# A change to a kernel

A Trainium2 kernel in Tile for eight cores. Each change is traced through the code before it is run; then its result is given, and at the end why.

## The inputs

From the reference program:

~~~python
D_MODEL = 2048
BATCH = 1
SEQ = 256
DEPTH = 1
DEC_BATCH = 1
DEC_SEQ = 256
PAST_LEN = 128
HEAD_DIM = 128
NA_HEADS = 8
GQA_Q_HEADS = 8
GQA_KV_HEADS = 2
GRID_W = 64
NA_ROWS_MAX = 8
NA_COLS = 16
NA_QCOL_BLOCK = 16
NA_KCOL_BLOCK = NA_QCOL_BLOCK + NA_COLS
Q_BLOCK = 128
ROPE_THETA = 10000.0
PLE_DIM = 256
D_FF = -(-8 * D_MODEL // (3 * 256)) * 256
RMS_EPS = 1e-6
NEG_INF = -1e30
NA_WIDTH = NA_HEADS * HEAD_DIM
GQA_Q_WIDTH = GQA_Q_HEADS * HEAD_DIM
GQA_KV_WIDTH = GQA_KV_HEADS * HEAD_DIM
IN_COLS = 3 * NA_WIDTH + GQA_Q_WIDTH + 2 * GQA_KV_WIDTH + 2 * D_MODEL
kernel_name = "hybrid_natten_gqa_sandwich_encoder"
_drawn_inputs = setup_float32
def setup_float32(seed: int = 0) -> dict:
    key = jax.random.key(0)
    ks = jax.random.split(key, 24)
    f32 = jnp.float32
    def w(k, shape, fan_in):
        return jax.random.normal(k, shape, f32) * fan_in ** -0.5
    def gain(k, shape):
        return 1.0 + 0.1 * jax.random.normal(k, shape, f32)
    return {
        "x_prompt": jax.random.normal(ks[0], (BATCH, SEQ, D_MODEL), f32),
        "x_sample": jax.random.normal(ks[1], (DEC_BATCH, DEC_SEQ, D_MODEL), f32),
        "p_prompt": jax.random.normal(ks[2], (DEPTH, BATCH, SEQ, PLE_DIM), f32),
        "p_sample": jax.random.normal(ks[3], (DEPTH, DEC_BATCH, DEC_SEQ, PLE_DIM), f32),
        "g_pre_mix": gain(ks[4], (DEPTH, D_MODEL)),
        "w_in": w(ks[5], (DEPTH, D_MODEL, IN_COLS), D_MODEL),
        "rpb": 0.1 * jax.random.normal(ks[6], (DEPTH, NA_HEADS, 2 * NA_ROWS_MAX - 1, 2 * NA_COLS - 1), f32),
        "g_q": gain(ks[7], (DEPTH, HEAD_DIM)),
        "g_k": gain(ks[8], (DEPTH, HEAD_DIM)),
        "w_branch_a": w(ks[9], (DEPTH, NA_WIDTH, D_MODEL), NA_WIDTH),
        "w_branch_b": w(ks[10], (DEPTH, GQA_Q_WIDTH, D_MODEL), GQA_Q_WIDTH),
        "w_out": w(ks[11], (DEPTH, D_MODEL, D_MODEL), D_MODEL),
        "g_post_mix": gain(ks[12], (DEPTH, D_MODEL)),
        "g_pre_ffn": gain(ks[13], (DEPTH, D_MODEL)),
        "w_ffn_in": w(ks[14], (DEPTH, D_MODEL, 2 * D_FF), D_MODEL),
        "w_ffn_out": w(ks[15], (DEPTH, D_FF, D_MODEL), D_FF),
        "g_post_ffn": gain(ks[16], (DEPTH, D_MODEL)),
        "w_ple": w(ks[17], (DEPTH, PLE_DIM, D_MODEL), PLE_DIM),
        "w_ple_gate": w(ks[18], (DEPTH, D_MODEL, D_MODEL), D_MODEL),
        "g_ple": gain(ks[19], (DEPTH, D_MODEL)),
    }
def setup_float32(seed=0):
    import zlib
    import numpy as np
    out = dict(_drawn_inputs(seed))
    spreads = {}
    factors = {}
    for name, (base, spread) in spreads.items():
        noise = np.random.default_rng([zlib.crc32(name.encode()), seed]).standard_normal(out[name].shape)
        drawn = base * np.exp(spread * noise) if base else spread * noise
        out[name] = __import__('jax').numpy.asarray(drawn.astype(out[name].dtype))
    for name, factor in factors.items():
        out[name] = (out[name] * factor).astype(out[name].dtype)
    return out
def setup_inputs():
    return {k: jnp.asarray(v).astype(jnp.bfloat16) for k, v in setup_float32(0).items()}
~~~

## The kernel

This version passes the check below. Parts that the changes do not touch are left out, as marked.

~~~python
import math
from contextlib import ExitStack, contextmanager
import ml_dtypes
import numpy as np
from concourse import mybir
import concourse.bass as bass
A = mybir.AluOpType
F = mybir.ActivationFunctionType
AX = mybir.AxisListType
BF = mybir.dt.bfloat16
F32 = mybir.dt.float32
G = [list(range(8))]
D = 2048
EPS = 1e-6
SCALE = 1.0 / math.sqrt(128.0)
def input_shard_spec():
    c = ("core_a", "core_b", "hbm")
    spec = {n: (None, None, c) for n in ("w_branch_a", "w_branch_b", "w_out", "w_ffn_out", "w_ple", "w_ple_gate")}
    for n in ("g_post_mix", "g_post_ffn", "g_ple"):
        spec[n] = (None, c)
    return spec
def rope_tables():
    t = np.arange(256)
    inv = 10000.0 ** (-np.arange(0, 64, 2, dtype=np.float32) / 64.0)
    cos, sin = [], []
    for pos in (t // 64, t % 64):
        ang = pos.astype(np.float32)[:, None] * inv[None, :]
        cos += [np.cos(ang), np.cos(ang)]
        sin += [-np.sin(ang), np.sin(ang)]
    return np.concatenate(cos + sin, axis=1).astype(np.float32)
def na_mask():
    qc = (np.arange(128) % 64)[:, None]
    kc = np.arange(64)[None, :]
    cs = np.clip(qc - 8, 0, 48)
    return np.where((kc >= cs) & (kc < cs + 16), 0.0, -1e30).astype(np.float32)
def kernel(tc, ins, outs):
    nc = tc.nc
    pid = nc.partition_id()
    V, S, P, T = nc.vector, nc.scalar, nc.gpsimd, nc.tensor
    SYNC = mybir.DependencyInfo(mybir.DependencyClass.Sync, mybir.DependencyReason.DATA)
# ... lines 41 to 49 left out
    with (
        tc.sbuf_pool(name="wp", bufs=1) as wp,
        tc.sbuf_pool(name="cp", bufs=1) as cp,
        tc.tile_pool(name="dr", bufs=1, space=bass.MemoryType.DRAM) as dr,
# ... lines 54 to 56 left out
        tc.psum_pool(name="pst", bufs=1) as pst,
    ):
        es = ExitStack()
        tp = ep = es.enter_context(tc.sbuf_pool(name="ep", bufs=2))
        def last_send():
            return next(i for i in reversed(nc.cur_bb.bb.instructions)
                        if i.engine == mybir.EngineType.Pool and "Broadcast" in type(i).__name__)
        def hold(stream):
            tc.hold_ready_signals(G, last_send(), stream=stream)
        def mm():
            return pmm.tile([128, 2, 256], F32, name="mm")
        chain = []
        def wload(out, in_, depth=4, after=None):
            i = nc.sync.dma_start(out=out, in_=in_)
            if len(chain) >= depth:
                tc.add_manual_dep(i.ins, chain[-depth].ins.name, SYNC, reason="throttle")
            if after is not None:
                tc.add_manual_dep(i.ins, after.ins.name, SYNC, reason="throttle")
            chain.append(i)
        es2 = ExitStack()
        es2.enter_context(tc.manual_schedule(engines={mybir.EngineType.PE, mybir.EngineType.DVE, mybir.EngineType.Activation}))
        idb = cp.tile([128, 128], BF, name="idb")
        P.dma_start(out=idb[:], in_=c_idb[:, :])
        grow = cp.tile([32, 128], BF, name="grow")
        S.dma_start(out=grow[0:16, :], in_=ins["g_pre_mix"][0].rearrange("(k p) -> k p", p=128))
        S.dma_start(out=grow[16:32, :], in_=ins["g_pre_ffn"][0].rearrange("(k p) -> k p", p=128))
        grow2 = cp.tile([4, 128], BF, name="grow2")
        P.dma_start(out=grow2[0:2, :], in_=ins["g_post_mix"][0].rearrange("(k p) -> k p", p=128))
        P.dma_start(out=grow2[2:4, :], in_=ins["g_post_ffn"][0].rearrange("(k p) -> k p", p=128))
        z = ep.tile([7, 128], BF, name="z", bufs=1)
        V.memset(z[:], 0.0)
        def bc_load(name, src, n):
            t = cp.tile([128, n], BF, name=name)
            a = src[0:1, :]
            P.dma_start(out=t[:], in_=bass.AP(a.tensor, a.offset, [[0, 128], [1, n]]))
            return t
        xin = (ins["x_prompt"][0], ins["x_sample"][0])
        xT = wp.tile([128, 16, 512], BF, name="xT")
        xsq = [wp.tile([128, 16, 256], BF, name=f"xsq{s}", tag="ag", bufs=3) for s in range(2)]
        def xload(s, t):
            i = nc.sync.dma_start_transpose(out=xT[:, :, (2 * s + t) * 128:(2 * s + t + 1) * 128],
                                            in_=xin[s][t * 128:(t + 1) * 128, :])
            chain.append(i)
        wi = ins["w_in"][0]
        def wsl(c0, n):
            return wi[:, bass.ds(c0, n)].rearrange("(k p) n -> p k n", p=128)
        wqkv = wp.tile([128, 16, 768], BF, name="wqkv", tag="wq_fa")
        c1 = wp.tile([128, 16384], BF, name="c1", tag="c1")
        wg = c1[:, 0:8192].rearrange("p (k n) -> p k n", k=16)
        xgT = c1[:, 8192:16384].rearrange("p (k n) -> p k n", k=16)
        kvh = pid // 4
        quart = pid % 4
        xload(0, 0)
        S.dma_start(out=wg[:, 0:8, 0:256], in_=wsl(pid * 256 + 4608, 256)[:, 0:8, :])
        xload(0, 1)
        xload(1, 0)
        xload(1, 1)
        for k in range(0, 16, 8):
            wload(wqkv[:, k:k + 8, 512:768], wsl(kvh * 256 + 4096, 256)[:, k:k + 8, :], 3)
        cb = ep.tile([128, 512], F32, name="cb", bufs=1)
        rope = cb[:].rearrange("p (t f) -> p t f", t=2)
        qcols = ((0, pid * 128), (128, pid * 128 + 1024), (256, pid * 128 + 2048), (384, pid * 128 + 3072))
        for i, k in ((0, 0), (0, 8), (1, 0), (1, 8), (2, 0), (3, 0), (2, 8), (3, 8)):
                dst, c0 = qcols[i]
                wload(wqkv[:, k:k + 8, dst:dst + 128], wsl(c0, 128)[:, k:k + 8, :], 3)
        wload(cb[:], c_big[:, 192:704], 3)
        ptok = ep.tile([128, 4, 256], BF, name="ptok", bufs=1)
        for k in range(0, 16, 4):
            if k == 0:
                for s, n in enumerate(("p_prompt", "p_sample")):
                    wload(ptok[:, 2 * s:2 * s + 2, :], ins[n][0, 0].rearrange("(t p) f -> p t f", p=128), 5)
            wload(wg[:, k:k + 4, 256:512], wsl(pid * 256 + 6656, 256)[:, k:k + 4, :], 5 if k < 8 else 3)
        wpl = wp.tile([128, 2, 256], BF, name="wpl")
        gple = cp.tile([128, 256], BF, name="gple")
        gpa = ins["g_ple"][0:1, :]
        wload(gple[:], bass.AP(gpa.tensor, gpa.offset, [[0, 128], [1, 256]]), 4)
        wload(wpl[:], ins["w_ple"][0].rearrange("(k p) n -> p k n", p=128), 5)
        r1 = wp.tile([128, 32, 256], BF, name="r1", tag="r1")
        wba, wo = r1[:, 0:16, :], r1[:, 16:32, :]
        for i, n in enumerate(("w_branch_a", "w_branch_b")):
            wr = ins[n][0].rearrange("(k p) n -> p k n", p=128)
            for k in range(0, 8, 4):
                wload(wba[:, 8 * i + k:8 * i + k + 4, :], wr[:, k:k + 4, :], 3 if i else 5)
        wf = wp.tile([128, 16, 1408], BF, name="wf")
        wfi = ins["w_ffn_in"][0]
        def wf_load(dst, c0, n, k, nk, depth=3, after=None):
            wload(wf[:, k:k + nk, dst:dst + n],
                  wfi[k * 128:(k + nk) * 128, bass.ds(pid * 704 + c0, n)].rearrange("(k p) n -> p k n", p=128), depth, after)
        wor = ins["w_out"][0].rearrange("(k p) n -> p k n", p=128)
        for k in range(0, 16, 4):
            wload(wo[:, k:k + 4, :], wor[:, k:k + 4, :], 3)
        for k in range(0, 12, 4):
            wf_load(0, 0, 256, k, 4)
            wf_load(768, 5632, 256, k, 4)
        def wf_load2(k0, k1, depth, after=None):
            for k in range(k0, k1, 2):
                wf_load(256, 256, 256, k, 2, depth, after)
                wf_load(1024, 5632 + 256, 256, k, 2, depth, after)
        c2 = wp.tile([128, 16384], BF, name="c2", tag="c1")
        wpg = c2[:, 11264:15360].rearrange("p (k n) -> p k n", k=16)
        fB = c2[:, 0:11264].rearrange("p (k n) -> p k n", k=44)
        wpgr = ins["w_ple_gate"][0].rearrange("(k p) n -> p k n", p=128)
        wfo = wp.tile([128, 44, 256], BF, name="wfo", tag="r1")
        def wfo_load(after):
            wfov = ins["w_ffn_out"][0].rearrange("(r f) n -> r f n", f=704)
            for j in range(5):
                for h in range(2):
                    wload(wfo[:, j * 8 + 4 * h:j * 8 + 4 * h + 4, :],
                          wfov[4 * h:4 * h + 4, j * 128:(j + 1) * 128, :].rearrange("r p n -> p r n"), 2, after)
            wrest = wfov[:, 640:704, :].rearrange("(m two) p n -> two p m n", two=2)
            for h in range(2):
                wload(wfo[64 * h:64 * h + 64, 40:44, :], wrest[h], 2, after)
            for k in range(0, 16, 4):
                wload(wpg[:, k:k + 4, :], wpgr[:, k:k + 4, :], 2)
        ones = cp.tile([128, 1], BF, name="ones")
        V.memset(ones[:], 1.0)
        mh = cp.tile([128, 2], F32, name="mh")
        P.memset(mh[:], -0.5)
        gT = cp.tile([128, 36], F32, name="gT")
        gTb = cp.tile([128, 16], BF, name="gTb")
        gpm = cp.tile([128, 2], F32, name="gpm")
        warm = ep.tile([128, 256], BF, name="warm", tag="gtmp")
        V.memset(warm[:], 1.0)
        pw = pst.tile([128, 256], F32, name="st")
        for _ in range(17):
            T.matmul(pw[:], warm[:, 0:128], warm[:], start=True, stop=True)
        pg = ptr.tile([128, 1024], BF, name="tr")
        T.transpose(pg[:, 0:32], grow[:], idb[0:32, 0:32])
        for _ in range(10):
            T.matmul(pw[:], warm[:, 0:128], warm[:], start=True, stop=True)
        V.tensor_copy(gTb[:], pg[:, 0:16])
        V.tensor_copy(gT[:, 0:32], pg[:, 0:32])
        def post_gains():
            pg = ptr.tile([128, 1024], BF, name="tr")
            T.transpose(pg[:, 0:4], grow2[:], idb[0:4, 0:4])
            V.tensor_copy(gT[:, 32:36], pg[:, 0:4])
            V.tensor_scalar(out=gpm[:], in0=gT[:, 32:34], scalar1=0.5, scalar2=None, op0=A.mult)
        def rstd(dst, ss, n, scale):
            m = tp.tile([128, 2], F32, name="rs_m")
            V.tensor_scalar(out=m[:, 0:n], in0=ss, scalar1=scale, scalar2=EPS, op0=A.mult, op1=A.add)
            return P.tensor_tensor(out=dst, in0=m[:, 0:n], in1=mh[:, 0:n], op=A.pow)
        rs0 = cp.tile([128, 4], F32, name="rs0")
        rb0 = [None, None]
        def tsl(s, t):
            return slice((2 * s + t) * 128, (2 * s + t + 1) * 128)
        def x_sq(s, t, h):
            return S.activation(out=xsq[s][:, h * 8:h * 8 + 8, t * 128:(t + 1) * 128], in_=xT[:, h * 8:h * 8 + 8, tsl(s, t)], func=F.Square)
        def x_g(s, t, es=None):
            for h in range(2):
                i = (es or (V, V))[h].tensor_tensor(out=xgT[:, h * 8:h * 8 + 8, tsl(s, t)], in0=xT[:, h * 8:h * 8 + 8, tsl(s, t)],
                                in1=gTb[:, h * 8:h * 8 + 8].rearrange("p (k o) -> p k o", o=1).to_broadcast([128, 8, 128]),
                                op=A.mult)
            return i
        pss = [None, None]
        def x_ss(s, t):
            if t == 0:
                pss[s] = ptr.tile([128, 512], F32, name="tr")
            for k in range(16):
                T.matmul(pss[s][:, t:t + 1], xsq[s][:, k, t * 128:(t + 1) * 128], ones[:], start=(k == 0), stop=(k == 15))
        def x_rs(s):
            return rstd(rs0[:, 2 * s:2 * s + 2], pss[s][:, 0:2], 2, 1.0 / D)
        rsb = ep.tile([128, 4], BF, name="rsb", bufs=1)
        def rb_cp(s):
            V.tensor_copy(rsb[:, 2 * s:2 * s + 2], rs0[:, 2 * s:2 * s + 2])
        def rbc(s):
            o = ep.tile([128, 256], F32, name=f"rb0_{s}", bufs=1)
            ps = pst.tile([128, 256], F32, name="st")
            for t in range(2):
                T.matmul(ps[:, t * 128:(t + 1) * 128], rsb[:, 2 * s + t:2 * s + t + 1].to_broadcast([128, 128]), idb[:],
                         start=True, stop=True)
            V.tensor_copy(o[:], ps[:])
            rb0[s] = o
        tg = cp.tile([128, 2, 2, 512], BF, name="tg")
        def b2(ap):
            return ap.rearrange("p (o f) -> p o f", o=1).to_broadcast([128, 2, 256])
        def gate_mm(ps, gi, s, c):
            for k in range(16):
                T.matmul(ps[:, c, :], wg[:, k, gi * 256 + c * 128:gi * 256 + (c + 1) * 128],
                         xgT[:, k, s * 256:(s + 1) * 256], start=(k == 0), stop=(k == 15))
        def gate_t(ps, s, t, h):
            for k in range(8 * h, 8 * h + 8):
                for c in range(2):
                    T.matmul(ps[:, c, t * 128:(t + 1) * 128], wg[:, k, c * 128:(c + 1) * 128],
                             xgT[:, k, (2 * s + t) * 128:(2 * s + t + 1) * 128],
                             start=(k == 0 and c == 0 and t == 0), stop=(k == 15), skip_group_check=True)
        def gate_fin(ps, gi, s):
            t_ = tp.tile([128, 2, 256], BF, name="gtmp")
            V.tensor_tensor(out=t_[:], in0=ps[:], in1=b2(rb0[s][:]), op=A.mult)
            S.activation(out=tg[:, gi, :, s * 256:(s + 1) * 256], in_=t_[:], func=F.Tanh, scale=0.5)
        xsel = ep.tile([128, 16, 128], BF, name="xsel", tag="x4k", bufs=1)
        rsel = ep.tile([128, 2], F32, name="rsel", bufs=1)
        ga0, ga1 = mm(), mm()
        x_g(0, 0)
        x_sq(0, 0, 0)
        S.dma_start(out=wg[:, 8:16, 0:256], in_=wsl(pid * 256 + 4608, 256)[:, 8:16, :])
        x_sq(0, 0, 1)
        gate_t(ga0, 0, 0, 0)
        x_g(0, 1)
        x_sq(0, 1, 0)
        x_sq(0, 1, 1)
        x_ss(0, 0)
        gate_t(ga0, 0, 1, 0)
        x_ss(0, 1)
        pow_a = x_rs(0)
        with tc.issue_after(pow_a.ins):
            P.dma_start(out=z[:, 48:79], in_=ins["rpb"][0].rearrange("h a b -> (h a) b")[bass.ds(pid * 15 + 4, 7), :])
            ropek = ep.tile([128, 1, 256], F32, name="ropek", bufs=1)
            P.dma_start(out=ropek[:, 0, :], in_=c_rope[bass.ds((pid % 2) * 128, 128), :])
            sel = cp.tile([128, 2], F32, name="sel")
            P.dma_start(out=sel[:], in_=c_sel[bass.ds(kvh * 128, 128), :])
            mask = ep.tile([128, 64], F32, name="mask", bufs=1)
            P.dma_start(out=mask[:], in_=c_big[:, 128:192])
            gk = bc_load("gk", ins["g_k"], 128)
            gq = bc_load("gq", ins["g_q"], 128)
            rep = dr.tile([7, 64, 128], BF, name="rep")
            P.dma_start(out=rep[:], in_=z[:].rearrange("p (o f) -> p o f", o=1).to_broadcast([7, 64, 128]))
        gate_t(ga0, 0, 0, 1)
        gate_t(ga0, 0, 1, 1)
        x_g(1, 0)
        sq_b = x_sq(1, 0, 0)
        x_sq(1, 0, 1)
        gate_t(ga1, 1, 0, 0)
        gate_t(ga1, 1, 0, 1)
        x_ss(1, 0)
        x_g(1, 1)
        x_sq(1, 1, 0)
        x_sq(1, 1, 1)
        rb_cp(0)
        V.tensor_copy(xsel[:], xgT[:, :, bass.ds(quart * 128, 128)])
        gate_t(ga1, 1, 1, 0)
        rbc(0)
        gate_fin(ga0, 0, 0)
        gate_t(ga1, 1, 1, 1)
        x_ss(1, 1)
        pow_b = x_rs(1)
        rb_cp(1)
        post_gains()
        def rope_tab(tab, g, n):
            C, Sn = tab[:, :, 0:128], tab[:, :, 128:256]
            gb = g[:].rearrange("p (o f) -> p o f", o=1).to_broadcast([128, n, 128])
            P.tensor_tensor(out=C, in0=C, in1=gb, op=A.mult)
            for t in range(n):
                sv = Sn[:, t, :].rearrange("p (a b c) -> p a b c", a=2, b=2)
                gv = g[:].rearrange("p (a b c) -> p a b c", a=2, b=2)
                for b in range(2):
                    P.tensor_tensor(out=sv[:, :, b, :], in0=sv[:, :, b, :], in1=gv[:, :, 1 - b, :], op=A.mult)
            return C, Sn
        def norm_rope(src, n, r, C, Sn, out):
            ss = tp.tile([128, 2], F32, name="ssq")
            jk = tp.tile([128, 128], BF, name="jk")
            for t in range(n):
                S.activation(out=jk[:], in_=src[:, t, :], func=F.Square, scale=r[:, t:t + 1], accum_out=ss[:, t:t + 1])
            t1 = tp.tile([128, 2, 128], F32, name="rt1", bufs=1)
            t2 = tp.tile([128, 2, 128], F32, name="rt2", bufs=1)
            V.tensor_tensor(out=t1[:, 0:n], in0=src, in1=C, op=A.mult)
            fac = tp.tile([128, 2], F32, name="fac")
            pw = rstd(fac[:, 0:n], ss[:, 0:n], n, 1.0 / 128)
            for t in range(n):
                iv = src[:, t, :].rearrange("p (a b c) -> p a b c", a=2, b=2)
                ov = t2[:, t, :].rearrange("p (a b c) -> p a b c", a=2, b=2)
                sv = Sn[:, t, :].rearrange("p (a b c) -> p a b c", a=2, b=2)
                for b in range(2):
                    V.tensor_tensor(out=ov[:, :, b, :], in0=iv[:, :, 1 - b, :], in1=sv[:, :, b, :], op=A.mult)
            V.tensor_tensor(out=t1[:, 0:n], in0=t1[:, 0:n], in1=t2[:, 0:n], op=A.add)
            def fin():
                V.tensor_tensor(out=fac[:, 0:n], in0=fac[:, 0:n], in1=r, op=A.mult)
                for t in range(n):
                    V.tensor_scalar(out=out[:, t, :], in0=t1[:, t, :], scalar1=fac[:, t:t + 1], scalar2=None, op0=A.mult)
            return pw, fin
        Ck, Sk = rope_tab(ropek, gk, 1)
        with tc.issue_after(pow_b.ins):
            bt = ep.tile([128, 2, 256], BF, name="bt", bufs=1)
            for h in range(2):
                for t in range(2):
                    src = bass.AP(rep.tensor, rep[:].offset + (3 - 2 * t - h) * 8192 + 63, [[127, 64], [8192, 4], [1, 64]])
                    P.dma_start(out=bt[64 * h:64 * h + 64, t, :].rearrange("p (a b) -> p a b", a=4), in_=src)
        pkv = mm()
        for k in range(16):
            T.matmul(pkv[:, 0, :], xsel[:, k, :], wqkv[:, k, 512:768], start=(k == 0), stop=(k == 15))
        rbc(1)
        gate_fin(ga1, 0, 1)
        kvp = ep.tile([128, 2, 128], BF, name="kvp", bufs=1)
        kn = ep.tile([128, 2, 128], BF, name="kn", tag="at")
        vt = ep.tile([128, 2, 128], BF, name="vt", tag="at")
        rv = ep.tile([128, 1], F32, name="rv", bufs=1)
        V.tensor_copy(rsel[:], rs0[:, bass.ds(quart, 1)].to_broadcast([128, 2]))
        V.tensor_tensor(out=rv[:], in0=rsel[:, 0:1], in1=sel[:, 1:2], op=A.mult)
        pkh = pkv[:, 0, :].rearrange("p (h d) -> p h d", h=2)
        S.mul(vt[:], pkh, rv[:])
        pow_k, kfin = norm_rope(pkh, 2, rsel[:], Ck.to_broadcast([128, 2, 128]), Sk.to_broadcast([128, 2, 128]), kn)
        with tc.issue_after(pow_k.ins):
            Cq, Sq = rope_tab(rope, gq, 2)
        for st_ in ("K", "at00", "at01", "at10", "at11", "m0"):
            tc.hold_ready_signals(G, pow_k.ins, stream=st_)
        qk = ep.tile([128, 2, 2, 256], BF, name="qk", bufs=1)
        def qk_mm(ps, s, i, k0, k1):
            for k in range(k0, k1):
                T.matmul(ps[:, i, :], wqkv[:, k, i * 128:(i + 1) * 128], xgT[:, k, s * 256:(s + 1) * 256],
                         start=(k == 0), stop=(k == 15))
        def qk_fin(ps, s):
            V.tensor_tensor(out=qk[:, s, :, :], in0=ps[:], in1=b2(rb0[s][:]), op=A.mult)
# ... lines 358 to 364 left out
        pk = ptr.tile([128, 1024], BF, name="tr")
# ... lines 366 to 369 left out
        kvall = ep.tile([128, 8, 2, 128], BF, name="kvall", tag="x4k", bufs=1)
# ... lines 371 to 373 left out
        kvs = ep.tile([128, 4, 2, 128], BF, name="kvs", bufs=1)
        va = ep.tile([128, 4, 128], BF, name="va", bufs=1)
        qn = ep.tile([128, 4, 128], BF, name="qn", bufs=1)
        qbT = ep.tile([128, 2, 256], BF, name="qbT", bufs=1)
        def vq(s):
            ps = mm()
            for kh in range(2):
                for t in range(2):
                    tt = 2 * s + t
                    for k in range(8 * kh, 8 * kh + 8):
                        T.matmul(ps[:, t, :], xgT[:, k, tt * 128:(tt + 1) * 128], wqkv[:, k, 256:512],
                                 start=(k == 0 and t == 0), stop=(k == 15), skip_group_check=True)
            return ps
        def vq_fin(ps, s):
            for t in range(2):
                S.mul(va[:, 2 * s + t, :], ps[:, t, 0:128], rs0[:, 2 * s + t:2 * s + t + 1])
            return norm_rope(ps[:, :, 128:256], 2, rs0[:, 2 * s:2 * s + 2], Cq, Sq, qn[:, 2 * s:2 * s + 2, :])[1]
        def qtr(s):
            pq = ptr.tile([128, 1024], BF, name="tr")
            for t in range(2):
                T.transpose(pq[:, t * 128:(t + 1) * 128], qn[:, 2 * s + t, :], idb[:])
            V.tensor_copy(qbT[:, s, :], pq[:, 0:256])
        biasm = ep.tile([128, 2, 256], F32, name="biasm", bufs=1)
        def scores(s, kind):
            ps = patt.tile([128, 2, 256], F32, name="att")
# ... lines 399 to 404 left out
            mx = tp.tile([128, 2], F32, name="mx")
            nm = tp.tile([128, 2], F32, name="nm")
            if kind == 0:
                sc = tp.tile([128, 2, 256], F32, name="f512")
                V.scalar_tensor_tensor(out=sc[:], in0=ps[:], scalar=SCALE, in1=biasm[:], op0=A.mult, op1=A.add)
                src, es_ = sc, 1.0
            else:
                src, es_ = ps, SCALE
            V.reduce_max(mx[:], src[:], axis=AX.X)
            V.tensor_scalar(out=nm[:], in0=mx[:], scalar1=-es_, scalar2=None, op0=A.mult)
            pe = tp.tile([128, 2, 256], BF, name="pe")
            sm = tp.tile([128, 2], F32, name="sm")
            for t in range(2):
                S.activation(out=pe[:, t, :], in_=src[:, t, :], func=F.Exp, bias=nm[:, t:t + 1], scale=es_,
                             accum_out=sm[:, t:t + 1])
            return pe, sm
        def norm_p(st):
            pe, sm = st
            V.reciprocal(sm[:], sm[:])
            for t in range(2):
                V.tensor_scalar(out=pe[:, t, :], in0=pe[:, t, :], scalar1=sm[:, t:t + 1], scalar2=None, op0=A.mult)
        def p_tr(st):
            pe = st[0]
            pt = ptr.tile([128, 1024], BF, name="tr")
            for kt in range(2):
                for t in range(2):
                    T.transpose(pt[:, kt * 256 + t * 128:kt * 256 + (t + 1) * 128], pe[:, t, kt * 128:(kt + 1) * 128], idb[:])
            pT = tp.tile([128, 2, 256], BF, name="pT")
            V.tensor_copy(pT[:].rearrange("p a b -> p (a b)"), pt[:, 0:512])
            return pT
        STR = ("A", "B")
        def agtile(name):
            return wp.tile([128, 8, 2, 256], BF, name=name, tag="ag", bufs=3)
        atall = [agtile("atall0"), agtile("atall1")]
        def pv(s, kind, pT):
            po = patt.tile([128, 2, 256], F32, name="att")
# ... lines 441 to 443 left out
            at = tp.tile([128, 256], BF, name="at", tag="at")
# ... lines 445 to 451 left out
        eT = cp.tile([128, 4, 256], BF, name="eT")
        def e_mm(s):
            pp = ptr.tile([128, 2, 512], BF, name="tr")
            for t in range(2):
                for k in range(2):
                    T.transpose(pp[:, k, t * 128:(t + 1) * 128], ptok[:, 2 * s + t, k * 128:(k + 1) * 128], idb[:])
            if s:
                pT2 = ep.tile([128, 2, 256], BF, name="pT2_1", tag="f512")[:].rearrange("p k (t f) -> p k t f", t=2)
            else:
                pT2 = wf[:, 0:4, 1280:1408].rearrange("p (k t) f -> p k t f", k=2)
            V.tensor_copy(pT2, pp[:, :, 0:256].rearrange("p k (t f) -> p k t f", t=2))
            return pT2
        def e_fin(s, pT2):
            if s:
                ps = mm()
            else:
                ps = ptr.tile([128, 2, 256], F32, name="tr")
            for t in range(2):
                for k in range(2):
                    T.matmul(ps[:, t, :], pT2[:, k, t, :], wpl[:, k, :], start=(k == 0), stop=(k == 1))
            def evac():
                S.copy(eT[:, 2 * s:2 * s + 2, :], ps[:])
            return evac
        def branch_mm(ps, s, br, cs=(0, 1), r0=0, r1=8):
            for c in cs:
                for r in range(r0, r1):
                    T.matmul(ps[:, c, :], wba[:, br * 8 + r, c * 128:(c + 1) * 128], atall[s][:, r, br, :],
                             start=(r == 0), stop=(r == 7))
        qk_mm(qps, 1, 1, 0, 16)
        V.tensor_tensor(out=biasm[:].rearrange("p a (b c) -> p (a b) c", c=64),
                        in0=bt[:].rearrange("p a (b c) -> p (a b) c", c=64),
                        in1=mask[:].rearrange("p (o c) -> p o c", o=1).to_broadcast([128, 8, 64]), op=A.add)
        na = [scores(0, 0), None]
        qk_fin(qps, 1)
# ... lines 486 to 502 left out
        for a in range(2):
            V.tensor_copy(kvs[:, :, a:a + 1, :], kvall[:, 4 * a:4 * a + 4, bass.ds(kvh, 1), :])
        gate_mm(gb, 1, 0, 1)
        pv(1, 0, pT)
# ... lines 507 to 529 left out
        pre = ep.tile([128, 1], BF, name="pre", bufs=1)
        S.activation(out=pre[:], in_=ones[:], func=F.Silu)
        es.close()
        tp = lp = es.enter_context(tc.sbuf_pool(name="lp", bufs=2, reuse_waits="tile"))
        pre2 = lp.tile([128, 1], BF, name="pre2", bufs=1)
        eg = lp.tile([128, 4, 256], BF, name="eg", bufs=1)
        hloc = lp.tile([128, 2, 512], F32, name="hloc", bufs=1)
        mmc = [1]
        def mm5():
            mmc[0] += 1
            if mmc[0] % 5 in (2, 4):
                return patt.tile([128, 2, 256], F32, name="att")
            return mm()
        def hook(hooks, key):
            if key in hooks:
                hooks[key]()
        mall = []
        for s in range(2):
# ... lines 548 to 556 left out
            u = tp.tile([128, 2, 256], F32, name="f512")
            V.scalar_tensor_tensor(out=u[:], in0=tg[:, 0, :, ts], scalar=1.0, in1=ps[:], op0=A.add, op1=A.mult)
            m2 = tp.tile([128, 2, 256], BF, name="m2")
            with tc.collective(replica_groups=G, shared_outs=[full[:]], sems=2, stream=f"m{s}") as cc:
                for c in range(2):
# ... lines 562 to 565 left out
                    u2 = tp.tile([128, 256], F32, name="u2", tag="gs", bufs=2)
# ... lines 567 to 573 left out
            if s == 0:
                hold("m1")
        V.tensor_copy(hloc[:], xT[:, bass.ds(pid * 2, 2), :])
        def bk(ap, n):
            return ap.rearrange("p (o f) -> p o f", o=1).to_broadcast([128, n, 256])
        def send(cc, i, dst, src):
            inc = cc.remote_dma_broadcast_einops(dst, src, remote_sem=cc.sems[i], repeat="R p f -> S p R f")
            cc.wait_inc(cc.sems[i], inc, acquire=[dst])
        @contextmanager
        def pq():
            last = next(i for i in reversed(nc.cur_bb.bb.instructions) if i.engine == mybir.EngineType.Pool)
            with tc.issue_after(last):
                yield
        class Stat:
            def __init__(self, s, name, scale=1.0 / D):
                self.s, self.name, self.scale = s, name, scale
            def mm(self, sq, cc=None, sem=0):
                ps = pst.tile([128, 256], F32, name="st")
                for t in range(2):
                    for c in range(2):
                        T.matmul(ps[:, t:t + 1], sq[:, c, t * 128:(t + 1) * 128], ones[:], start=(c == 0), stop=(c == 1))
                o = tp.tile([128, 2], F32, name="stl")
                self.cp = V.tensor_copy(o[:], ps[:, 0:2])
                if cc is None:
                    self.send(o)
                else:
                    send(cc, sem, self.rec[:], o[:])
            def alloc(self):
                self.rec = tp.tile([128, 8, 2], F32, name="strec", bufs=4)
            def send(self, o):
                self.alloc()
                with tc.collective(replica_groups=G, shared_outs=[self.rec[:]], sems=1, stream="s" + STR[self.s]) as cc:
                    send(cc, 0, self.rec[:], o[:])
            def red(self):
                sm = tp.tile([128, 2], F32, name="stsum")
                V.reduce_sum(sm[:], self.rec[:].rearrange("p r t -> p t r"), axis=AX.X)
                self.r = tp.tile([128, 2], BF, name="strb")
                self.pow = rstd(self.r[:], sm[:], 2, self.scale)
            def bc(self):
                ps = ptr.tile([128, 512], F32, name="tr")[:, 0:256]
                for t in range(2):
                    T.matmul(ps[:, t * 128:(t + 1) * 128], self.r[:, t:t + 1].to_broadcast([128, 128]), idb[:],
                             start=True, stop=True)
                return ps
        class Sandwich:
            def __init__(self, s, gcol, sqs, name):
                self.s, self.gcol, self.sqs, self.name = s, gcol, sqs, name
                self.pay = tp.tile([128, 2, 256], BF, name="pay")
                self.sq = tp.tile([128, 2, 256], BF, name="sq")
                self.full = agtile(f"{name}all{s}")
                self.st = Stat(s, name)
            def sqc(self, ps, c):
                self.mmps = ps
                S.activation(out=self.sq[:, c, :], in_=ps[:, 0, :], func=F.Square, scale=self.sqs)
            def pay_c(self, c):
                if self.name == "mix" and self.s and c:
                    S.mul(self.pay[:, c, :], self.mmps[:, 0, :], self.gcol[:, c:c + 1])
                else:
                    V.tensor_scalar(out=self.pay[:, c, :], in0=self.mmps[:, 0, :], scalar1=self.gcol[:, c:c + 1], scalar2=None,
                                    op0=A.mult)
                send(self.cc, c, self.full[:, :, c, :], self.pay[:, c, :])
            def c0(self, ps):
                self.sqc(ps, 0)
                self.st.alloc()
                self.cm = tc.collective(replica_groups=G, shared_outs=[self.full[:], self.st.rec[:]], sems=3, stream=f"x{self.s}")
                self.cc = self.cm.__enter__()
                self.pay_c(0)
                if self.name == "mix" and self.s == 0:
                    hold("x1")
            def c1(self, ps):
                self.sqc(ps, 1)
            def stat_mm(self):
                self.st.mm(self.sq, self.cc, 2)
                self.pay_c(1)
                self.cm.__exit__(None, None, None)
                if self.name == "mix":
                    for n in (("sA", "f0", "g0"), ("sB", "f1", "g1"))[self.s]:
                        hold(n)
                if self.name == "y":
                    hold("z")
            def red(self):
                self.st.red()
            def bc(self):
                self.ps = self.st.bc()
                self.rbb = tp.tile([128, 256], BF, name="rbb")
                V.tensor_copy(self.rbb[:], self.ps)
            def views(self, c, r0, n, t=None):
                t0, nt = (0, 256) if t is None else (t * 128, 128)
                ts = slice(self.s * 256 + t0, self.s * 256 + t0 + nt)
                return (self.full[:, r0:r0 + n, c, t0:t0 + nt],
                        xT[:, :, ts].rearrange("p (r c) f -> p r c f", c=2)[:, r0:r0 + n, c, :])
            def cmul(self, c, r0, n, t=None, e=V):
                fv, xv = self.views(c, r0, n, t)
                rb = self.rbb[:] if t is None else self.rbb[:, t * 128:(t + 1) * 128]
                e.tensor_tensor(out=fv, in0=fv, in1=rb.rearrange("p (o f) -> p o f", o=1).to_broadcast([128, n, rb.shape[-1]]),
                                op=A.mult)
            def cadd(self, c, r0, n, t=None):
                fv, xv = self.views(c, r0, n, t)
                V.tensor_tensor(out=xv, in0=xv, in1=fv, op=A.add)
            def chunk(self, c, r0, n, par=1):
                self.cmul(c, r0, n)
                self.cadd(c, r0, n)
                self.cg(c, r0, n, par)
            def cg(self, c, r0, n, par=1):
                fv, xv = self.views(c, r0, n)
                if self.name == "mix":
                    for i in range(n):
                        k = 2 * (r0 + i) + c
                        if i % 2 == par:
                            V.tensor_scalar(out=fv[:, i, :], in0=xv[:, i, :], scalar1=gT[:, 16 + k:17 + k], scalar2=None,
                                            op0=A.mult)
                        else:
                            S.mul(fv[:, i, :], xv[:, i, :], gT[:, 16 + k:17 + k])
            def local(self):
                ts = slice(self.s * 256, (self.s + 1) * 256)
                yg = tp.tile([128, 2, 256], F32, name="yg")
                V.tensor_tensor(out=yg[:], in0=self.pay[:], in1=bk(self.ps, 2), op=A.mult)
                self.last = V.tensor_tensor(out=hloc[:, :, ts], in0=hloc[:, :, ts], in1=yg[:], op=A.add)
        KSEQ = list(range(0, 16, 2)) + list(range(1, 16, 2))
        def sq_h(s):
            sq = tp.tile([128, 2, 256], BF, name="sq")
            S.activation(out=sq[:], in_=hloc[:, :, s * 256:(s + 1) * 256], func=F.Square)
            return sq
        def wout(s, sw, hooks):
            for c in range(2):
                ps = mm5()
                for i, k in enumerate(KSEQ):
                    hook(hooks, (c, i))
                    T.matmul(ps[:, 0, :], wo[:, k, c * 128:(c + 1) * 128], mall[s][:, k // 2, k % 2, :],
                             start=(i == 0), stop=(i == 15))
                (sw.c0, sw.c1)[c](ps)
# ... lines 705 to 707 left out
        def sa_bc():
            sa.bc()
            with pq():
                sa.cmul(0, 4, 4, None, P)
# ... lines 712 to 715 left out
        sa.cadd(0, 0, 1)
        sa.cadd(0, 1, 1)
        sa.cg(0, 0, 1, 0)
        sa.cg(0, 1, 1)
        def rest_a():
            sa.cmul(0, 2, 2)
            sa.cadd(0, 2, 2)
            sb.stat_mm()
            with pq():
                sa.cmul(1, 4, 4, None, P)
            sa.cg(0, 2, 2)
            sa.cadd(0, 4, 4)
            sa.cmul(1, 0, 4)
            sa.cg(0, 4, 4)
            sa.cadd(1, 0, 4)
            sb.red()
            sa.cg(1, 0, 4)
            sa.cadd(1, 4, 4)
            sa.cg(1, 4, 4)
            sa.local()
            sqb.append(sq_h(0))
        def strips():
            for k in range(0, 16, 8):
                wf_load(512, 512, 192, k, 8, 3, r2[0].cp)
            for k in range(0, 16, 8):
                wf_load(1280, 5632 + 512, 128, k, 8, 3)
                wf_load(704, 5632 + 640, 64, k, 8, 3)
            wfo_load(sa.last)
        sqb, gcc = [], []
        r2 = [Stat(0, "r2"), Stat(1, "r2")]
        r2b = [None, None]
        def r2_bc(s):
            ps = r2[s].bc()
            r2b[s] = tp.tile([128, 256], F32, name="r2b")
            V.tensor_copy(r2b[s][:], ps)
        fall = []
        def ffn_in(s, sw, hooks):
            def rhs(k):
                return sw.full[:, k // 2, k % 2, :]
            fa = fB if s else wp.tile([128, 44, 256], BF, name="fall0", tag="wq_fa")[:]
            fr = tp.tile([64, 8, 256], BF, name="fr", bufs=1)
            fall.append(fa)
            fl = tp.tile([128, 5, 256], BF, name="fl", bufs=1)
            fs = tp.tile([64, 256], BF, name="fs", bufs=1)
            def lhs(gu, j, k):
                return wf[:, k, gu * 768 + j * 128:gu * 768 + (j + 1) * 128]
            def evac(cc, j, psg, psu, dst, n):
                gs = tp.tile([128, 256], BF, name="gs")
                V.tensor_tensor(out=gs[0:n], in0=psg, in1=r2b[s][0:n], op=A.mult)
                sl = tp.tile([128, 256], BF, name="sl")
                S.activation(out=sl[0:n], in_=gs[0:n], func=F.Silu)
                us = tp.tile([128, 256], BF, name="us")
                V.tensor_tensor(out=us[0:n], in0=psu, in1=r2b[s][0:n], op=A.mult)
                V.tensor_tensor(out=dst, in0=sl[0:n], in1=us[0:n], op=A.mult)
                if j < 5:
                    send(cc, j % 2 if j < 2 else j - 2, fa[:, j * 8:(j + 1) * 8, :], fl[:, j, :])
                else:
                    send(cc, 3, fr[:], fs[:])
            def evj(cc, j):
                evac(cc, j, pss[j][:, 0, :], pss[j][:, 1, :], fl[:, j, :], 128)
            def jmm(j, gu):
                if gu == 0:
                    pss.append(mm5())
                jk(j, gu, 0, 16)
            def jk(j, gu, k0, k1):
                for k in range(k0, k1):
                    T.matmul(pss[j][:, gu, :], lhs(gu, j, k), rhs(k), start=(k == 0), stop=(k == 15))
# ... lines 783 to 824 left out
            def rest():
                for h in range(2):
                    V.tensor_copy(fa[64 * h:64 * h + 64, 40:44, :], frv[:, h, :, :])
# ... lines 828 to 840 left out
        rest0 = ffn_in(0, sa, hooks)
        P.tensor_tensor(out=eg[:], in0=eT[:], in1=bk(gple[:], 4), op=A.mult)
        rest1 = ffn_in(1, sb, {("k", 8): lambda: r2_bc(1), "e1": rest0})
        S.activation(out=pre2[:], in_=ones[:], func=F.Sigmoid)
        def ffn_out(s, sw, hooks):
            for c in range(2):
                ps = mm5()
                for kt in range(44):
                    hook(hooks, (c, kt))
                    T.matmul(ps[:, 0, :], wfo[:, kt, c * 128:(c + 1) * 128], fall[s][:, kt, :], start=(kt == 0), stop=(kt == 43))
                (sw.c0, sw.c1)[c](ps)
        ya = Sandwich(0, gT[:, 34:36], 1.0, "y")
        ffn_out(0, ya, {(0, 38): rest1})
        class YHalf:
            def __init__(self, t):
                self.t = t
                self.ts = slice(t * 128, (t + 1) * 128)
            def mm(self, hooks):
                t = self.t
                self.ps = []
                for c in range(2):
                    self.ps.append(mm5())
                    fs = slice(c * 128, (c + 1) * 128)
                    for kt in range(44):
                        hook(hooks, (c, kt))
                        T.matmul(self.ps[c][:, 0, 0:128], wfo[:, kt, fs], fall[1][:, kt, self.ts], start=(kt == 0), stop=(kt == 43))
                    S.activation(out=ysq[:, t, fs], in_=self.ps[c][:, 0, 0:128], func=F.Square)
                    if c == 0:
                        self.pay(0)
            def pay(self, c):
                S.mul(ypay[:, self.t, c * 128:(c + 1) * 128], self.ps[c][:, 0, 0:128], gT[:, 34 + c:35 + c])
            def stat(self, e):
                t = self.t
                ps = pst.tile([128, 256], F32, name="st")
# ... lines 875 to 887 left out
            def red(self, e):
                t = self.t
                sm = ysm[:, t:t + 1]
                if e is S:
                    jk = tp.tile([128, 8], F32, name="stjk")
                    S.activation(out=jk[:], in_=yrec[:, t, :], func=F.Copy, scale=1.0 / D, bias=EPS / 8, accum_out=sm)
                else:
                    m = tp.tile([128, 2], F32, name="rs_m")
                    V.reduce_sum(m[:, 0:1], yrec[:, t, :], axis=AX.X)
                    V.tensor_scalar(out=sm, in0=m[:, 0:1], scalar1=1.0 / D, scalar2=EPS, op0=A.mult, op1=A.add)
                with pq():
                    self.pow = P.tensor_tensor(out=yr[:, t:t + 1], in0=sm, in1=mh[:, 0:1], op=A.pow)
            def bc(self, e):
                t = self.t
                ps = ptr.tile([128, 512], F32, name="tr")[:, 0:128]
                T.matmul(ps, yr[:, t:t + 1].to_broadcast([128, 128]), idb[:], start=True, stop=True)
                if e is S:
                    S.copy(yrb[:, t, :], ps)
                else:
                    V.tensor_copy(yrb[:, t, :], ps)
            def views(self, c, r0, n):
                ts = slice(256 + self.t * 128, 384 + self.t * 128)
                return (yfull[:, r0:r0 + n, self.t, c * 128:(c + 1) * 128],
                        xT[:, :, ts].rearrange("p (r c) f -> p r c f", c=2)[:, r0:r0 + n, c, :])
            def cmul(self, c, r0, n, e=V):
                fv, xv = self.views(c, r0, n)
                e.tensor_tensor(out=fv, in0=fv, in1=yrb[:, self.t:self.t + 1, :].to_broadcast([128, n, 128]), op=A.mult)
            def cadd(self, c, r0, n):
                fv, xv = self.views(c, r0, n)
                V.tensor_tensor(out=xv, in0=xv, in1=fv, op=A.add)
            def all(self, n=4):
                for c in range(2):
                    for r0 in range(0, 8, n):
                        self.cmul(c, r0, n)
                        self.cadd(c, r0, n)
        class Ple:
            def __init__(self, s, ps):
                self.s = s
                self.ps = ps
            def mm(self, i0, n, ts=(0, 1)):
                s = self.s
                for i in range(i0, i0 + n):
                    k = KSEQ[i]
                    for t in ts:
                        T.matmul(self.ps[t][:, 0, :], xT[:, k, s * 256 + t * 128:s * 256 + (t + 1) * 128], wpg[:, k, :],
                                 start=(i == 0), stop=(i == 15))
            def alloc(self):
                s = self.s
                self.th = tp.tile([128, 2, 256], BF, name="th", tag="pay")
                self.z = tp.tile([128, 2, 256], BF, name="z", tag="sq")
                self.zg = tp.tile([128, 2, 256], BF, name="zg", tag="m2")
                self.o = tp.tile([128, 2], F32, name="stl")
                self.rec = tp.tile([128, 2, 8], F32, name="strec", bufs=4)
                self.sm = tp.tile([128, 2], F32, name="stsum")
                self.r = tp.tile([128, 2], F32, name="str")
                self.dg = tp.tile([128, 2, 128], BF, name="dg")
# ... lines 944 to 951 left out
            def sig(self, t):
                S.activation(out=self.th[:, t, :], in_=self.ps[t][:, 0, :], func=F.Sigmoid)
            def zmul(self, t, e=None):
                (e or V).tensor_tensor(out=self.z[:, t], in0=self.th[:, t], in1=eT[:, 2 * self.s + t], op=A.mult)
            def zgmul(self, e, t):
                self.zgi = e.tensor_tensor(out=self.zg[:, t], in0=self.th[:, t], in1=eg[:, 2 * self.s + t, :], op=A.mult)
            def ssq(self, t, e):
                jk = tp.tile([128, 256], BF, name="jk2", tag="sl")
                if e is S:
                    S.activation(out=jk[:], in_=self.z[:, t, :], func=F.Square, accum_out=self.o[:, t:t + 1])
                else:
                    V.scalar_tensor_tensor(out=jk[:], in0=self.z[:, t, :], scalar=1.0, in1=self.z[:, t, :], op0=A.mult,
                                           op1=A.mult, accum_out=self.o[:, t:t + 1])
            def send_stat(self, t):
                sem = cc.sems[4 * self.s + 2 * t]
                inc = cc.remote_dma_broadcast_einops(self.rec[:, t, :], self.o[:, t:t + 1], remote_sem=sem,
                                                     repeat="R p f -> S p (R f)")
                cc.wait_inc(sem, inc, acquire=[self.rec[:, t, :]])
            def send_z(self, t):
                src = self.zg if self.s else self.th
                send(cc, 4 * self.s + 2 * t + 1, self.foR[:, t], src[:, t, :])
            def red(self, t, e):
                sm = self.sm[:, t:t + 1]
                if e is S:
                    jk = tp.tile([128, 8], F32, name="stjk")
                    S.activation(out=jk[:], in_=self.rec[:, t, :], func=F.Copy, scale=1.0 / D, bias=EPS / 8, accum_out=sm)
                else:
                    m = tp.tile([128, 2], F32, name="rs_m")
                    V.reduce_sum(m[:, 0:1], self.rec[:, t, :], axis=AX.X)
                    V.tensor_scalar(out=sm, in0=m[:, 0:1], scalar1=1.0 / D, scalar2=EPS, op0=A.mult, op1=A.add)
                P.tensor_tensor(out=self.r[:, t:t + 1], in0=sm, in1=mh[:, 0:1], op=A.pow)
            def own_copy(self):
                s = self.s
                self.xo = tp.tile([128, 2, 256], BF, name="xo", tag="yg")
                with pq():
                    P.tensor_copy(self.xo[:], xT[:, bass.ds(pid * 2, 2), s * 256:(s + 1) * 256])
            def own(self):
                s = self.s
                xo = self.xo
                ps = ptr.tile([128, 2, 256], F32, name="tr")
                for t in range(2):
                    for c in range(2):
                        T.matmul(ps[:, t, c * 128:(c + 1) * 128], xo[:, c, t * 128:(t + 1) * 128], idb[:],
                                 start=(t == 0 and c == 0), stop=False, skip_group_check=True)
                self.ht = ps
            def of(self, t):
                T.matmul(self.ht[:, t, :], self.dg[:, t, :], self.zg[:, t, :], start=False, stop=True, skip_group_check=True)
                S.copy(self.th[:, t, :], self.ht[:, t, :])
            def store_g(self, t):
                i = nc.sync.dma_start(out=outs[self.s][0, t * 128:(t + 1) * 128, :].rearrange("p (q f) -> p q f", q=4),
                                      in_=self.fo[:, t])
                tc.add_manual_dep(i.ins, (pb.zgi if t else y1.cp).ins.name, SYNC, reason="order")
            def diag1(self, e, t):
                if e is S:
                    S.mul(self.dg[:, t, :], idb[:], self.r[:, t:t + 1])
                else:
                    V.tensor_scalar(out=self.dg[:, t, :], in0=idb[:], scalar1=self.r[:, t:t + 1], scalar2=None, op0=A.mult)
            def htr(self, t, q):
                s = self.s
                kind = next(banks)
                if kind == "a":
                    ps = patt.tile([128, 512], F32, name="att")
                elif kind == "t":
                    ps = ptr.tile([128, 512], F32, name="tr")
                else:
                    ps = pmm.tile([128, 512], F32, name="mm")
# ... lines 1018 to 1021 left out
            def fin(self, t, q, ps, e):
                T.matmul(ps[:], self.dg[:, t, :], self.fo[:, t, q, :], start=False, stop=True, skip_group_check=True)
                dst = fout[:, t, q * 512:(q + 1) * 512]
                if e is S:
                    S.copy(dst, ps[:])
                else:
                    V.tensor_copy(dst, ps[:])
            def store(self, t, c0=0, n=2048):
                nc.sync.dma_start(out=outs[self.s][0, t * 128:(t + 1) * 128, c0:c0 + n], in_=fout[:, t, c0:c0 + n])
        banks = iter("attm" "mmta")
        fout = c2[:, 0:4096].rearrange("p (t f) -> p t f", t=2)
        ypay = tp.tile([128, 2, 256], BF, name="pay")
        ysq = tp.tile([128, 2, 256], BF, name="sq")
        yrb = tp.tile([128, 2, 128], BF, name="rbb")
        yo = tp.tile([128, 2], F32, name="stl")
        ysm = tp.tile([128, 2], F32, name="stsum")
        yr = tp.tile([128, 2], BF, name="strb")
        yrec = tp.tile([128, 2, 8], F32, name="strec", bufs=4)
# ... lines 1040 to 1043 left out
        def h_y():
            ya.bc()
            for c in range(2):
                ya.cmul(c, 0, 8, 0)
                ya.cadd(c, 0, 8, 0)
        def h_y1(c):
            ya.cmul(c, 0, 8, 1)
            ya.cadd(c, 0, 8, 1)
# ... lines 1052 to 1055 left out
        def pbm(u, t):
            c, r0, n = un[u]
            pb.mm(8 * c + r0, n, (t,))
        def a0_z():
            pa.sig(0)
            pa.zmul(0)
            h_y1(1)
            pa.ssq(0, S)
            with pq():
                pa.zgmul(P, 0)
            with pq():
                pa.send_stat(0)
        def a0_r():
            with pq():
                pa.red(0, S)
            pa.diag1(S, 0)
        def a0_o():
            pa.of(0)
            with pq():
                pa.send_z(0)
# ... lines 1076 to 1159 left out
~~~

## The check

Each version is built for the chip and then run in the instruction-level simulator with its race detector on. The run must end, and the outputs must be finite and agree with the reference within bounds. A version can fail by a data race, a semaphore race, a deadlock, NaN or inf, wrong values, a read of memory that it has not written, or a refusal by the build. The simulator fills memory that was never written with NaN and refuses most reads of bytes that still belong to an earlier tile. Tile gives a tile its slot at its first write; tiles of one tag take their slots in the order in which the code first writes them, while other ready work may be reordered; a deadlock over slots is found when the kernel is built.

## Change 1, to the kernel above

~~~diff
--- before.py
+++ after.py
@@ -78,7 +78,7 @@
         idb = cp.tile([128, 128], BF, name="idb")
         P.dma_start(out=idb[:], in_=c_idb[:, :])
         grow = cp.tile([32, 128], BF, name="grow")
-        S.dma_start(out=grow[0:16, :], in_=ins["g_pre_mix"][0].rearrange("(k p) -> k p", p=128))
+        nc.sync.dma_start(out=grow[0:16, :], in_=ins["g_pre_mix"][0].rearrange("(k p) -> k p", p=128))
         S.dma_start(out=grow[16:32, :], in_=ins["g_pre_ffn"][0].rearrange("(k p) -> k p", p=128))
         grow2 = cp.tile([4, 128], BF, name="grow2")
         P.dma_start(out=grow2[0:2, :], in_=ins["g_post_mix"][0].rearrange("(k p) -> k p", p=128))
@@ -128,8 +128,6 @@
             wload(wg[:, k:k + 4, 256:512], wsl(pid * 256 + 6656, 256)[:, k:k + 4, :], 5 if k < 8 else 3)
         wpl = wp.tile([128, 2, 256], BF, name="wpl")
         gple = cp.tile([128, 256], BF, name="gple")
-        gpa = ins["g_ple"][0:1, :]
-        wload(gple[:], bass.AP(gpa.tensor, gpa.offset, [[0, 128], [1, 256]]), 4)
         wload(wpl[:], ins["w_ple"][0].rearrange("(k p) n -> p k n", p=128), 5)
         r1 = wp.tile([128, 32, 256], BF, name="r1", tag="r1")
         wba, wo = r1[:, 0:16, :], r1[:, 16:32, :]
@@ -268,8 +266,8 @@
             P.dma_start(out=mask[:], in_=c_big[:, 128:192])
             gk = bc_load("gk", ins["g_k"], 128)
             gq = bc_load("gq", ins["g_q"], 128)
-            rep = dr.tile([7, 64, 128], BF, name="rep")
-            P.dma_start(out=rep[:], in_=z[:].rearrange("p (o f) -> p o f", o=1).to_broadcast([7, 64, 128]))
+            rep = dr.tile([7, 128], BF, name="rep")
+            P.dma_start(out=rep[:], in_=z[:])
         gate_t(ga0, 0, 0, 1)
         gate_t(ga0, 0, 1, 1)
         x_g(1, 0)
@@ -328,7 +326,7 @@
             bt = ep.tile([128, 2, 256], BF, name="bt", bufs=1)
             for h in range(2):
                 for t in range(2):
-                    src = bass.AP(rep.tensor, rep[:].offset + (3 - 2 * t - h) * 8192 + 63, [[127, 64], [8192, 4], [1, 64]])
+                    src = bass.AP(rep.tensor, rep[:].offset + (3 - 2 * t - h) * 128 + 63, [[-1, 64], [128, 4], [1, 64]])
                     P.dma_start(out=bt[64 * h:64 * h + 64, t, :].rearrange("p (a b) -> p a b", a=4), in_=src)
         pkv = mm()
         for k in range(16):
@@ -737,6 +735,9 @@
         def strips():
             for k in range(0, 16, 8):
                 wf_load(512, 512, 192, k, 8, 3, r2[0].cp)
+                if k == 0:
+                    gpa = ins["g_ple"][0:1, :]
+                    wload(gple[:], bass.AP(gpa.tensor, gpa.offset, [[0, 128], [1, 256]]), 3)
             for k in range(0, 16, 8):
                 wf_load(1280, 5632 + 512, 128, k, 8, 3)
                 wf_load(704, 5632 + 640, 64, k, 8, 3)
~~~

### Trace

1. The hunks in order.
 - Hunk 1: the load of `grow[0:16, :]` moves from the ACT queue to SP; `cp` tile `grow`, shape [32,128] BF.
 - Hunk 2: the early `wload` of `gple` is removed from the SP chain; the tile stays declared. Later `chain[-depth]` indices shift by one.
 - Hunk 3: DRAM tile `rep` shrinks from [7,64,128] to [7,128]; its write takes `z[:]` without a broadcast.
 - Hunk 4: the source pattern for `bt` becomes row stride 128, partition step -1.
 - Hunk 5: `gple` is loaded inside `strips()` between the two 192-column `wf` loads, depth 3.

2. Hunk 1, bytes and order. The two halves of `grow` land in partitions 0-15 and 16-31, now from two queues. The reader is `T.transpose(pg[:, 0:32], grow[:], idb[0:32, 0:32])`, which names the whole tile, so Tile places waits on both DMAs. The destination range and the source rearrangement are the old ones: 16 rows of 128 bf16.

3. Hunk 1, queue neighbours. The next SP work is `xload(0, 0)`, a DMA transpose. Does a plain DMA beside a transpose corrupt it? The Trainium skill's DMA page limits the corruption to two transposing streams and says a transpose next to ordinary DMAs needs nothing. All four `xload` calls stay on SP, so there is one transposing stream. The new DMA is not appended to `chain`, so it shifts no throttle index. It has no cast, so HWDGE may carry it, and ACT, its former queue, was HWDGE too.

4. Hunk 2, throttle indices. With `gple` gone, `wload(wpl..., 5)` and the following `wba` loads find `chain[-5]` and `chain[-3]` one entry earlier while the window spans the hole. Each dependency still points backwards to an instruction already created. The chain is far longer than 5 at that point: 4 transposes, 2 + 8 + 1 loads, then the `ptok` and `wg` loads. Neither a negative index past the start nor a forward edge can arise. The throttle edges carry no data meaning, because Tile tracks RAW and WAR on the tiles separately.

5. Hunk 3, the write. `z` is [7,128] BF: `V.memset(z[:], 0.0)` writes all of it, and columns 48:79 are then loaded from `rpb`. `P.dma_start(out=rep[:], in_=z[:])` therefore writes all 7*128 = 896 elements of `rep`. Shapes match and nothing is left unwritten. The readers of `rep` in the printed lines are the four `bt` loads.

6. Hunk 4, values. The old address is `(3-2t-h)*8192 + 63 + 127p + 8192a + c`. Since 127p + 63 = 128p + (63-p), this is row (3-2t-h)+a, copy p, column 63-p+c; every copy equals the `z` row. The new address is `(3-2t-h)*128 + 63 - p + 128a + c`: the same row and column 63-p+c.
 - p=0, c=0: column 63 in both. p=31, c=10: column 42 in both. p=63, c=63: column 63 in both.
 - The column never leaves its row: minimum 63-63+0 = 0, maximum 63-0+63 = 126, below 128.
 - Rows: h=0,t=0 gives 3..6; h=1,t=0 gives 2..5; h=0,t=1 gives 1..4; h=1,t=1 gives 0..3. All lie in 0..6.
 The lowest element is 0 and the highest 6*128+126 = 894, inside 896. The values are the same.

7. Hunk 4, legality. Does a DMA accept a step of -1? The side with the negative step is DRAM, not SBUF, so the partition rules do not touch it. The destination is `bt[64*h:64*h+64, t, :]` split as [64,4,64], matching counts 64,4,64. The last dim of the source keeps step 1, so each descriptor moves a contiguous 128-byte run and no element-sized descriptors arise. Source rows overlap between partitions, and the DMA page allows a source to repeat; only destinations must name each element once. The page gives no ban on a negative outer step, but the Trainium skill does not say that one is accepted either. This point stays open as a risk of H.

8. Hunk 4, ordering. Is the RAW on `rep` still seen with a pattern whose first element is not its lowest? The writer covers 0..895. Even a range formed only upwards from the offset, for example from 63 for t=h=1, intersects that write, so the dependency does not hang on how the lower end is formed. Here the order comes from the write's completion semaphore, not the Pool queue order, since a queue does not order a DMA's read after an earlier DMA's write of the same bytes; Tile generates that wait from the `rep` dependency. `bass.AP(rep.tensor, ...)` names the same tensor as before.

9. Hunk 5, names and first read. `gple` is declared before `strips`, and the load inside it uses `ins` from the enclosing scope. The printed reader is `P.tensor_tensor(out=eg[:], in0=eT[:], in1=bk(gple[:], 4), op=A.mult)`, traced after `rest0 = ffn_in(0, sa, hooks)`. The call of `strips` is in left-out lines. The same function, however, writes `wf` columns 512:704 and 1280:1472, which `lhs(gu, j, k)` reads in part for j=4, with 768 as the second base. The matmuls of `ffn_in(0)` need those columns, so in code that yields right values `strips` is traced before them, and thus before `eg`. Whether a left-out line reads `gple` earlier is not visible; the only visible use is this one.

10. Hunk 5, slot. `gple` is its own name in `cp` with `bufs=1`; no other printed tile carries that tag, so a late first write takes no one's slot. Size is unchanged at 512 bytes per partition.

11. Hunk 5, deadlock. Call the chain entries W0 (after `r2[0].cp`), g, W8, A0, B0, A8, B8. g waits on the entry two before W0, a prior load. A0 waits on W0 and B0 waits on g, so g comes before B0. Can the Pool wait for `eg` hold up g? g needs only earlier SP loads, and if SP issues it behind W0, also `r2[0].cp`, a DVE copy traced before `strips`. `ffn_in(0)` already needs W0 and B0 before its last sends, and those sends precede `eg`. Nothing behind `eg` on Pool feeds g. No cycle is formed.

12. Hunk 5, waits around it. W8 still has `after` = `r2[0].cp` and a depth-3 edge, now one entry later. The `wfo_load(sa.last)` loads keep their edges on `sa.last`; their depth-2 edges reach back only into B8 and A8. The broadcast source `[[0, 128], [1, 256]]` is the old pattern, and its destination names each element once.

13. Weighing. The values of `bt` are identical, `gple` is written before its visible reader, the SP chain has only backward edges, and `grow` is whole before the transpose. The riskiest new access is the read of `rep` with step -1; the line `[[-1, 64], [128, 4], [1, 64]]` at offset `(3 - 2 * t - h) * 128 + 63` stays within elements 0..894 and the write of `rep[:]` covers them. What remains is whether the builder takes a negative DRAM step. The forecast is a pass.

Verdict before the run: it passes the check (chance of passing: 80 in 100).

### Result

The version was refused by the build.

~~~text
ValueError: I-483: neuron-cc cannot compile the DMA traced at kernel.py:392. Its source access pattern on rep_322 is [[-1, 64], [128, 4], [1, 64]] ([step, count] in elements, after Bass reshaped it to match the other side), starting at element 447. Dim 0 has a step of -1, and only a later dim may step backwards through DRAM. Issue one DMA for each step of dim 0, or copy in forward order and reorder afterwards (a matmul with a flipped identity reverses the partitions of finite values).
~~~

## Trying a fix

The message refuses the source of a `bt` load: on `rep`, dim 0 has step -1. Element 447 is 3 * 128 + 63, the offset for h = 0, t = 0, the first of four such loads; the other three carry the same pattern. Hunk 4 wrote it because hunk 3 left one copy per row, and partition p starts at column 63 - p. Step 7 left this acceptance open. Dim 0 feeds the partitions, so with the rows stored as they are the backward step cannot move to a later dim. A forward step can come from copies: copy q of a row, entered at column 63 - 32g - q, gives step 128 - 1 = 127. With 32 copies, two groups g cover 64 partitions, and `rep` stays at half its former size. A single copy would need 64 loads per pair or a flip on TensorE. No other printed DMA steps backwards.

~~~diff
--- before.py
+++ after.py
@@ -267,6 +267,6 @@
             gk = bc_load("gk", ins["g_k"], 128)
             gq = bc_load("gq", ins["g_q"], 128)
-            rep = dr.tile([7, 128], BF, name="rep")
-            P.dma_start(out=rep[:], in_=z[:])
+            rep = dr.tile([7, 32, 128], BF, name="rep")
+            P.dma_start(out=rep[:], in_=z[:].rearrange("p (o f) -> p o f", o=1).to_broadcast([7, 32, 128]))
         gate_t(ga0, 0, 0, 1)
         gate_t(ga0, 0, 1, 1)
@@ -327,6 +327,9 @@
             for h in range(2):
                 for t in range(2):
-                    src = bass.AP(rep.tensor, rep[:].offset + (3 - 2 * t - h) * 128 + 63, [[-1, 64], [128, 4], [1, 64]])
-                    P.dma_start(out=bt[64 * h:64 * h + 64, t, :].rearrange("p (a b) -> p a b", a=4), in_=src)
+                    for g in range(2):
+                        src = bass.AP(rep.tensor, rep[:].offset + (3 - 2 * t - h) * 4096 + 63 - 32 * g,
+                                      [[127, 32], [4096, 4], [1, 64]])
+                        p0 = 64 * h + 32 * g
+                        P.dma_start(out=bt[p0:p0 + 32, t, :].rearrange("p (a b) -> p a b", a=4), in_=src)
         pkv = mm()
         for k in range(16):
~~~

Every step is now positive. Partition 32g + q reads copy q at column 63 - 32g - q + c, between 0 and 126, so values match. The highest element is 6 * 4096 + 127 * 31 + 126 = 28639, inside 28672, all written by the broadcast. Eight loads replace four, with disjoint destinations, so `biasm` waits for more completions. The remaining risk is a second fault hidden behind the refusal, chiefly the later `gple` load in `strips`; it looks acyclic. Chance of passing: 84 in 100.

The patched version passed the check.

The run confirms that a dim 0 step of 127 over 32 copies builds and gives right values, in the simulator and not on a chip. The patch cures the fault and gives up half of the shrinking of `rep`. Hunks 1, 2 and 5 passed together with it. "A single copy would need 64 loads per pair or a flip on TensorE" says too much: a row stored in reverse would be read with +1 in dim 0 and -1 in the last dim, untried here.

## Why change 1 failed

The rule that decides the case comes from the build's message: the leading dim of a DMA source in DRAM may not step backwards, while a later dim may. Values and bounds play no part in it. Before the change, the 64 stored copies of each row protected the `bt` loads: moving to the next copy while starting one column lower is still a forward step.

On a chip. The build refuses this version, so no program exists and nothing reaches a chip.

The trace in hindsight. Step 7 met the fault and left it: it asked "Does a DMA accept a step of -1?", set the partition rules aside and closed with "This point stays open as a risk of H". Step 13 then forecast a pass over that open point. What was assumed is that a pattern correct in value and in bounds also compiles. The printed code held a hint: the kernel before the change stored 64 copies of each row in `rep` and used the odd step 127, a way, at 64 times the space, to get a descending start column with a positive leading step. That is a hint only; the exact rule is in the message.

The arithmetic of step 6 stands. In step 9 the range "1280:1472" is false: `wf` has only 1408 columns, and `wf_load(704, 5632 + 640, 64, k, 8, 3)` writes columns 704:768. The true destinations are 512:704, 704:768 and 1280:1408. `lhs(gu, j, k)` covers 512:640 and 1280:1408 with j=4 at both bases, and a left-out matmul of `ffn_in` reads the slice `wf[:, k, 640:768]`, so the conclusion of the step is unaffected. Step 4 is also wrong in a detail: only the three depth-5 loads after the removed `gple` find their throttle edge one entry earlier, while the depth-3 `wba` loads reach back to `wpl` and the first `wba` load with or without the change. Its conclusion, that all edges point backwards, holds. The patched version keeps hunks 1, 2 and 5, and half of the shrinking of `rep`.

To carry over. When a DMA source in DRAM steps backwards, check which dim of the pattern carries the negative step once it is matched to the other side: the message shows that the build refuses it in dim 0, whatever the values and bounds.
